# A change to a kernel

A Trainium2 kernel in raw Bass. Each change is traced through the code before it is run; then its result is given, and at the end why.

## The inputs

From the reference program:

~~~python
D_MODEL = 1024
BATCH = 1
SEQ = 256
DEPTH = 2
N_A_LAYERS = DEPTH // 2
N_B_LAYERS = DEPTH - N_A_LAYERS
GLA_HEADS = 4
GLA_KEY_DIM = D_MODEL // 2
GLA_VAL_DIM = D_MODEL
GLA_HK = GLA_KEY_DIM // GLA_HEADS
GLA_HV = GLA_VAL_DIM // GLA_HEADS
GLA_GATE_RANK = 16
GLA_GATE_NORM = 16.0
GLA_CHUNK = 64
A_PROJ = 2 * GLA_KEY_DIM + 2 * GLA_VAL_DIM + GLA_GATE_RANK
SWA_HEAD_DIM = 64
SWA_Q_HEADS = D_MODEL // SWA_HEAD_DIM
SWA_GROUP = 8
SWA_KV_HEADS = SWA_Q_HEADS // SWA_GROUP
WINDOW = 128
BLOCK = 128
KV_PROJ = 2 * SWA_KV_HEADS * SWA_HEAD_DIM
REL_BUCKETS = 32
REL_MAX_DIST = 128
D_FF = 4 * D_MODEL
EPS = 1e-6
NEG = -1e30
DEPTH_2 = 1
GRID_W = 64
HEAD_DIM_A = 128
N_Q_HEADS_A = 8
N_KV_HEADS_A = 2
ROPE_THETA = 10000.0
Q_BLOCK = 128
HEAD_DIM_B = 64
N_HEADS_PER_DIL = 4
DIL_PAIRS = ((128, 1), (512, 4), (2048, 16))
N_HEADS_B = N_HEADS_PER_DIL * len(DIL_PAIRS)
BAND_BLOCK = 64
N_REL_BUCKETS = 32
REL_MAX_DIST_2 = 1024
D_FF_2 = 4 * D_MODEL
D_PLE = 256
NORM_EPS = 1e-6
def setup_inputs(seed=0):
    out = dict(first_inputs(seed))
    for name, value in second_inputs(seed + 1).items():
        if name != "x":
            out[name + "_2"] = value
    return out
def setup_inputs(seed=0):
    import zlib
    import numpy as np
    out = dict(_drawn_inputs(seed))
    spreads = {}
    factors = {'a_onorm': 5.153,
     'kv_norm': 8.0,
     'b_sinks': 6.324,
     'ln_mlp': 3.58,
     'ln_final': 2.669,
     'norm_mix_g_2': 4.493,
     'b_gate_2': 8.0,
     'q_norm_g_2': 8.0,
     'k_norm_g_2': 8.0,
     'norm_ple_g_2': 62.84,
     'norm_mlp_g_2': 3.688}
    for name, (base, spread) in spreads.items():
        noise = np.random.default_rng([zlib.crc32(name.encode()), seed]).standard_normal(out[name].shape)
        drawn = base * np.exp(spread * noise) if base else spread * noise
        out[name] = __import__('jax').numpy.asarray(drawn.astype(out[name].dtype))
    for name, factor in factors.items():
        out[name] = (out[name] * factor).astype(out[name].dtype)
    return out
~~~

## The kernel

This version passes the check below. Parts that the changes do not touch are left out, as marked.

~~~python
from contextlib import ExitStack
import concourse.bass as bass
from concourse import mybir
import numpy as np
ALU = mybir.AluOpType
ACT = mybir.ActivationFunctionType
F32 = mybir.dt.float32
F32R = mybir.dt.float32r
I32 = mybir.dt.int32
AX = mybir.AxisListType.X
T, D, FF = 256, 1024, 4096
EPS = 1e-6
# ... lines 13 to 15 left out
    def then_inc(self, *a):
        return self
# ... lines 18 to 22 left out
class Marks:
    def __init__(self, nc, ctx, banks):
        self.nc, self.ctx, self.banks = nc, ctx, banks
        self.sems, self.value, self.tile, self.blocks = {}, {}, {}, []
# ... lines 27 to 29 left out
        self.n, self.used, self.held, self.met, self.before = {}, {}, {}, {}, {}
# ... lines 31 to 34 left out
    def up(self, name, key=0, step=1):
        self.n[name] = self.n.get(name, 0) + step
        self.value[name, key] = (name, self.n[name])
        return self.sem(name), step
    def up_dma(self, name, key=0):
        return self.up("d_" + name, key, 16)
    def at(self, name, key=0):
        if not self.counted:
            return self.value.get((name, key), (name, 0))
        return self.value[name, key]
    def dma(self, name, key=0):
        return self.at("d_" + name, key)
    def due(self, who, *events):
        for name, v in events:
            if v and self.met.get((who, name), 0) < v:
                self.met[who, name] = v
                yield self.sem(name), v
    def take(self, tile, *ns):
        if not self.counted:
            self.before[tile] = [self.held[n] for n in ns if n in self.held]
            self.used[ns[0]] = self.used.get(ns[0], 0) + 1
            self.tile[tile] = ns[0], self.used[ns[0]], self.before[tile]
            for n in ns:
                self.held[n] = tile
        return self.banks[:, ns[0], :]
    def bank(self, tile):
        return self.banks[:, self.tile[tile][0] if tile in self.tile else 0, :]
# ... lines 62 to 70 left out
    def filled(self, tile):
        return self.sem("ps%d_full" % self.tile[tile][0]), 1
    def emptied(self, tile):
        return self.sem("ps%d_read" % (self.tile[tile][0] if tile in self.tile else 0)), 1
    def full(self, tile):
        b, n, _ = self.tile.get(tile, (0, 0, 0))
        return "ps%d_full" % b, n
    def empty(self, tile):
        b, n, _ = self.tile.get(tile, (0, 0, 0))
        return "ps%d_read" % b, n
# ... lines 81 to 96 left out
        self.S, self.A = S, A
        M, RR, xs = S["M"], S["RR"], S["xs"]
        self.M, self.x, self.xs, self.G, self.RB, self.st = M, S["x"], xs, S["G"], S["RB"], S["st"]
        self.ident, self.raw, self.hi, self.lo = S["ident"], S["raw"], S["hi"], S["lo"]
# ... lines 101 to 104 left out
        self.hT, self.yT = (self.hT2[:, :, 0:T], self.hT2[:, :, T:2 * T]), parts(4096)
# ... lines 106 to 114 left out
        self.V = M[:, 8192:10240].rearrange("p (c n) -> p c n", c=2)
# ... lines 116 to 138 left out
        self.SG = M[:, 6144:8192].rearrange("p (c n) -> p c n", c=2)
# ... lines 140 to 166 left out
LAST = [(0, 0, 512), (1, 0, 512), (0, 512, 1024), (1, 512, 768), (1, 768, 1024)]
GAIN = {0: 0, 1: 16, 2: 8, 3: 24, 4: 76, 5: 48, 6: 56}
def x_ready(K, s, c, n):
    if s == 0:
        return K.dma("x%d" % n)
    if s in (1, 5):
        return K.empty(("pa" if s == 1 else "po", 512 * n, c))
    if s == 3:
        return K.empty(("pr", n, c))
    return K.empty(("dn", {2: 0, 4: 1, 6: 2}[s], n, c))
# ... lines 177 to 180 left out
def tensor_program(pe, K, V):
    A, x, ident = V.A, V.x, V.ident
    hT, yT, uT, oB = V.hT, V.yT, V.uT, V.oB
    turn = {"misc": 0, "acc": 0, "block": 0}
    count = {"qk": 0}
    def misc():
        turn["misc"] += 1
        return 4 + (turn["misc"] - 1) % 4
# ... lines 189 to 195 left out
    def due(*events):
        return K.due("pe", *events)
    def take(tile, *banks):
        b = K.take(tile, *banks)
        for w in due(*K.vacant(tile)):
            pe.wait_ge(*w)
        return b
    def mm(out, lhsT, rhs, start, stop):
        return pe.matmul(out, lhsT, rhs, start=start, stop=stop, skip_group_check=True)
    def tr(out, in_):
        n = in_.shape[0]
        return pe.transpose(out, in_, ident[0:n, 0:n])
# ... lines 208 to 214 left out
    def stand_high(out, j, hi, cols, xT, ks, ready, first):
        for k in ks:
            await_(K.at("w_hi", (0, k // 2) if j == 0 and k < 4 else j), ready(k))
# ... lines 218 to 224 left out
    def weights_stand(out, j, hi, lo, cols, xT, ks, ready, first, last):
        stand_high(out, j, hi, cols, xT, ks, ready, first)
        return stand_low(out, j, lo, cols, xT, ks, last)
    def k_tiles(part):
        return [part[:, k, :] for k in range(part.shape[1])]
    def weights_move(out, j, hi, lo, cols, xT, tok, ks, k0, ready, first, last):
        for k in ks:
            await_(K.at("w_hi", j), ready(k))
# ... lines 233 to 243 left out
        hi = V.hi[:, j % NS, 0:kt * n].rearrange("p (k n) -> p k n", k=kt)
        lo = V.lo[:, j % NS, 0:kt * n].rearrange("p (k n) -> p k n", k=kt)
        return j, hi, lo
    def gemm_a(name, w, c0, n, xT, ready, hook=None, after=None):
        kt = xT[0].shape[1]
        for f in range(0, n, 256):
# ... lines 250 to 271 left out
            t.then_inc(*K.filled(tile))
# ... lines 273 to 276 left out
    def gemm_up(name, w, c0, n, ready, hook=None):
        def part(b, i, j, hi, lo, ks):
            for k in ks:
                await_(K.at("w_hi", j), ready(k))
# ... lines 281 to 286 left out
        for f in range(0, n, 256):
# ... lines 288 to 298 left out
            if not hook:
                t.then_inc(*K.filled(tile))
                K.value["w_used", j] = K.full(tile)
                yield
        for tile, b, j, hi, lo in blocks if hook else []:
            for i in range(2):
                t = part(b, i, j, hi, lo, range(4, 8))
            t.then_inc(*K.filled(tile))
            K.value["w_used", j] = K.full(tile)
            yield
    def gemm_b(name, w, c0, n, xT, ready, pairs=None, short=()):
        xT = xT if isinstance(xT[0], list) else [k_tiles(part) for part in xT]
        kt = len(xT[0])
        for f in range(0, n, 512):
# ... lines 313 to 316 left out
            for k0 in range(0, kt, per):
                j, hi, lo = block(w[k0 * 128:(k0 + per) * 128, c0 + f:c0 + f + m], per, m)
                for c in range(2):
# ... lines 320 to 323 left out
                    t = weights_move(bank[c][:, 0:mc], j, hi, lo, slice(0, mc), xT, slice(c * 128, c * 128 + 128),
                                     range(k0, k0 + per), k0, ready, k0 == 0, k0 + per == kt)
                    if k0 + per == kt:
                        t.then_inc(*K.filled(tile))
                    if c == 0:
                        yield
                if k0 + per == kt:
                    K.value["w_used", j] = K.full(tile)
                else:
                    t.then_inc(*K.up("w_used", j))
                yield
# ... lines 335 to 342 stand in the diff
                for w in due(K.dma("id"), x_ready(K, s, c, k // 4)):
                    pe.wait_ge(*w)
                t = tr(b[:, j * 256 + c * 128:j * 256 + c * 128 + 128], x[:, c, k * 128:k * 128 + 128])
        t.then_inc(*K.filled(tile))
    def norm_early(s):
        norm_turn(s, 0)
        norm_turn(s, 1)
    def norm_rest(s):
# ... lines 351 to 356 stand in the diff
        b = take(tile, misc())
        for w in due(K.at("dg", s), K.at("ones")):
            pe.wait_ge(*w)
        mm(b[:, 0:256], V.S["ones"][:, :], V.S["dg"][:, :, :].rearrange("p c t -> p (c t)"), True, True).then_inc(
            *K.filled(tile))
    def turn_parts(name, src, half, ready):
        for i in range(2):
            k2 = 4 * half + 2 * i
            tile = (name, half, i)
            b = take(tile, misc())
            for w in due(ready):
                pe.wait_ge(*w)
            for j in range(2):
                for c in range(2):
                    t = tr(b[:, j * 256 + c * 128:j * 256 + c * 128 + 128],
                           src[:, c, (k2 + j) * 128:(k2 + j) * 128 + 128])
            t.then_inc(*K.filled(tile))
# ... lines 374 to 381 left out
    def mlp(l, up, down, s, after):
# ... lines 383 to 400 left out
        def last_chunk(c4):
# ... lines 402 to 405 left out
            for n, c in ((0, 0), (0, 1), (1, 0), (1, 1)):
# ... lines 407 to 414 left out
                t.then_inc(*K.filled(("dn", l, n, c)))
            K.value["w_used", blocks[1][0]] = K.full(("dn", l, 1, 1))
# ... lines 417 to 425 left out
    def spin(n):
        for w in due(K.at("ones")):
# ... lines 428 to 440 stand in the diff
    kdt, kt_, qt, VV, AT, ST = V.kdt, V.kt, V.qt, V.V, V.AT, V.ST
    def after_qk(f):
# ... lines 443 to 445 left out
    g = gemm_a(("qk",), W, 0, 1024, hT, h_ready(0), lambda: norm_rest(0), after_qk)
    for _ in range(4):
        next(g)
    run_all((gemm_a(("glr",), W, 3072, 16, hT, h_ready(0)), 1))
    tile = ("g", 1)
    b = take(tile, misc())
    for w in due(K.dma("g16", 6)):
        pe.wait_ge(*w)
    tr(b[:, 0:60], V.M[0:60, 15000:15128]).then_inc(*K.filled(tile))
    tabs, sel = V.S["tabs"], V.S["sel"]
    def line(i):
# ... lines 457 to 465 left out
        t.then_inc(*K.filled(tile))
    def gates():
        for h2 in range(2):
# ... lines 469 to 475 left out
            t.then_inc(*K.filled(tile))
# ... lines 477 to 486 left out
    def attn_gla():
        for h2 in range(2):
# ... lines 489 to 497 left out
            t.then_inc(*K.filled(tile))
            yield
            tile = ("at", h2)
# ... lines 501 to 508 left out
            t.then_inc(*K.filled(tile))
            yield
        v_ready = [K.empty(("v", f, c)) for f in (0, 512) for c in range(2)]
        def states(h2, *chunks):
# ... lines 513 to 515 left out
            for j in range(2):
                h = 2 * h2 + j
                for c, b in zip(chunks, banks_):
# ... lines 519 to 522 left out
                    if j == 1:
                        t.then_inc(*K.filled(("gs", c, h2)))
# ... lines 525 to 531 left out
        for c2 in range(2):
            for h2 in range(2):
# ... lines 534 to 546 left out
                t.then_inc(*K.filled(tile))
# ... lines 548 to 568 left out
    turn_parts("to", V.O, 0, K.at("gated", 0))
    run_all((gg, 1))
    last_use("hT_free", 1)
    project("pa", A["a_w_out"][0], 1, "to", lambda: turn_parts("to", V.O, 1, K.at("gated", 1)))
    mlp(0, A["w_up"][0], A["w_down"][0], 1, 2)
    last_use("mlp_end", 0)
    kvT, oT = yT, yT
    jq, hq, lq = block(A["b_w_q"][0][:, 0:256], 8, 256)
# ... lines 577 to 593 stand in the diff
    t.then_inc(*K.filled(("q2",)))
    K.value["w_used", jq] = K.full(("q2",))
    rows_scale(2)
    kv_part(0, range(4, 8)).then_inc(*K.filled(("kk",)))
    kv_part(1, range(4, 8)).then_inc(*K.filled(("vt",)))
    K.value["w_used", jk] = K.full(("vt",))
    def q_ready(p):
        return K.empty(("q2",) if p < 2 else ("q", p))
    def scores(p):
# ... lines 603 to 606 left out
        for w in due(q_ready(p), K.empty(("kk",))):
# ... lines 608 to 612 left out
        t.then_inc(*K.filled(tile))
    def turned(p):
# ... lines 615 to 623 left out
        t.then_inc(*K.filled(tile))
    def values(p):
# ... lines 626 to 639 left out
        t.then_inc(*K.filled(tile))
    def v_turned():
# ... lines 642 to 646 left out
        t.then_inc(*K.filled(("kv",)))
# ... lines 648 to 660 left out
    def q_products():
        for f in (256, 512, 768):
            j, hi, lo = block(A["b_w_q"][0][:, f:f + 256], 8, 256)
            for i in range(2):
# ... lines 665 to 667 left out
                t.then_inc(*K.filled(tile))
                yield
            K.value["w_used", j] = K.full(tile)
    def projection():
        w, o_parts = A["b_w_out"][0], [k_tiles(part) for part in oT]
        for k0, n in ((0, 0), (0, 1), (4, 0), (4, 1)):
            j, hi, lo = block(w[k0 * 128:k0 * 128 + 512, 512 * n:512 * n + 512], 4, 512)
            for c in range(2):
# ... lines 676 to 682 left out
                if k0:
                    t.then_inc(*K.filled(tile))
# ... lines 685 to 875 left out
    t.then_inc(*K.filled(("pT",)))
# ... lines 877 to 882 left out
    for f in (0, 512):
        bs = acc_pair()
        tiles = [(("pg", i), take(("pg", i), misc() if i == 4 else bs[LAST[i][0]])) + LAST[i]
                 for i in range(5) if LAST[i][1] // 512 * 512 == f]
        for k0 in (0, 4):
            j, hi, lo = block(A["w_ple_gate_2"][0][k0 * 128:k0 * 128 + 512, f:f + 512], 4, 512)
            for tile, b, c, n0, n1 in tiles:
                t = weights_move(b[:, 0:n1 - n0], j, hi, lo, slice(n0 - f, n1 - f), h_parts, slice(c * 128, c * 128 + 128),
                                 range(k0, k0 + 4), k0, ready, k0 == 0, k0 == 4)
                if k0:
                    t.then_inc(*K.filled(tile))
# ... lines 894 to 897 left out
    j, hi, lo = block(A["w_ple_2"][0][:, 768:1024], 2, 256)
    tile = ("pw", 768, 1)
    b = take(tile, misc())
    weights_move(b[:, 0:256], j, hi, lo, slice(0, 256), [k_tiles(part) for part in pT], slice(128, 256), range(2), 0,
                 lambda k: K.empty(("pT",)), True, True).then_inc(*K.filled(tile))
def vector_program(dve, K, V):
    A, M, x, xs, G, RB, st = V.A, V.M, V.x, V.xs, V.G, V.RB, V.st
    S, hT, yT, oB = V.S, V.hT, V.yT, V.oB
# ... lines 906 to 908 left out
    def due(*events):
        return K.due("dve", *events)
    def tt(out, a, b, op):
        return dve.tensor_tensor(out, a, b, op)
# ... lines 913 to 916 left out
    def stt(out, a, s, b, op0, op1):
        return dve.scalar_tensor_tensor(out=out, in0=a, scalar=s, in1=b, op0=op0, op1=op1)
# ... lines 919 to 922 left out
    def lows_to(n):
        while block["lo"] < min(n, len(K.blocks)):
            j = block["lo"]
            block["lo"] += 1
            _, kt, m = K.blocks[j]
            r, h, l = V.raw[:, j % 3, 0:kt * m], V.hi[:, j % NS, 0:kt * m], V.lo[:, j % NS, 0:kt * m]
            half = kt * m // 2
            for w in due(K.at("w_hi", j)):
                dve.wait_ge(*w)
            tt(l[:, 0:half], r[:, 0:half], h[:, 0:half].bitcast(F32), ALU.subtract)
            tt(l[:, half:], r[:, half:], h[:, half:].bitcast(F32), ALU.subtract).then_inc(*K.up("w_lo", j))
    def take(beside=0):
        block["i"] += 1
        lows_to(block["i"] + 1)
    def early():
        lows_to(block["i"] + 2)
# ... lines 939 to 960 left out
    def norm_lows(s, k2, col, lo, hi):
        b = K.bank(("nt", s, k2))
        for j in range(2):
            k = 2 * k2 + j
            t = stt(lo[:, k, :], b[:, j * 256:j * 256 + 256], G[:, col + k:col + k + 1], hi[:, k, :].bitcast(F32),
# ... lines 966 to 971 stand in the diff
        t.then_inc(*(K.up("hT_lo", (s, k2)) if s == 2 else K.emptied(("nt", s, k2))))
    def norm_early(s):
        norm_turn(s, 0)
        norm_turn(s, 1)
    def norm_rest(s):
        for k2 in (2, 3):
            norm_turn(s, k2)
    def kv_lows(*k2s):
        for k2 in k2s:
            for w in due(K.at("kv_hi", k2), K.at("mlp_end", 0)):
                dve.wait_ge(*w)
            norm_lows(2, k2, 32, yT[1], yT[0]).then_inc(*K.emptied(("nt", 2, k2)))
# ... lines 984 to 1004 left out
    def turn_parts(name, half, free):
        for i in range(2):
            tile = (name, half, i)
            k2 = 4 * half + 2 * i
            for w in due(K.at("tp_hi", tile)):
                dve.wait_ge(*w)
            h_, l_ = V.two(yT[0], k2), V.two(yT[1], k2)
            b = K.bank(tile)
            if name == "ty" and half == 0:
                h_, l_ = hT[0][:, k2 + 4:k2 + 6, :], hT[1][:, k2 + 4:k2 + 6, :]
                b = b.rearrange("p (k t) -> p k t", k=2)
            tt(l_, b, h_.bitcast(F32), ALU.subtract).then_inc(*K.emptied(tile))
    def add_x(tile, n, c):
# ... lines 1018 to 1020 left out
        tt(xc, xc, K.bank(tile), ALU.add).then_inc(*K.emptied(tile))
    def add_scaled(tile, n, c, s):
# ... lines 1023 to 1025 left out
        stt(xc, K.bank(tile), st[:, 6 + c:7 + c], xc, ALU.mult, ALU.add).then_inc(*K.emptied(tile))
# ... lines 1027 to 1034 left out
    def mlp(l, s, after):
        state = {"n": 0, "late": []}
        def fill(n):
            tile = ("up", l, n // 2 * 2, n % 2 * 256)
# ... lines 1039 to 1042 left out
            tt(r2, r2, K.pair(tile, T), ALU.add).then_inc(*K.emptied(tile))
            for w in due(K.empty(tile)):
                dve.wait_ge(*w)
            stt(r, r, 0.0, r, ALU.max, ALU.mult).then_inc(*K.up("up_u", (l, n)))
            state["late"].append(n)
        def u_lows():
            for n in state["late"]:
                for w in due(K.at("u_hi", (l, n))):
                    dve.wait_ge(*w)
                tt(V.u_part(n, 1), V.up_r(n), V.u_part(n, 0).bitcast(F32), ALU.subtract).then_inc(*K.up("u_lo", (l, n)))
# ... lines 1053 to 1079 left out
    dve.tensor_copy(G[:, 0:16], K.bank(("g", 0))[:, 0:16]).then_inc(*K.emptied(("g", 0)))
    for w in due(K.empty(("g", 0))):
        dve.wait_ge(*w)
    def first_low(i):
        h = (slice(0, 512), slice(512, 1024), slice(1024, 2048))[i]
        for w in due(K.at("w_hi", (0, i) if i < 2 else 0)):
            dve.wait_ge(*w)
        tt(V.lo[:, 0, h], V.raw[:, 0, h], V.hi[:, 0, h].bitcast(F32), ALU.subtract).then_inc(
            *K.up("w_lo", (0, i) if i < 2 else 0))
    norm_early(0)
    first_low(0)
    first_low(1)
# ... lines 1092 to 1097 stand in the diff
    def ev_qk(f):
        if f == 0:
            diagonals(0)
        if f == 256:
            rows_scale(0)
        for f2 in {0: [], 256: [0, 256]}.get(f, [f]):
# ... lines 1104 to 1106 left out
            stt(M[:, 2 * f2:2 * f2 + 512], K.bank(tile), 128 ** -0.5 if f2 < 512 else 1.0, RB[:, :], ALU.mult,
# ... lines 1108 to 1123 left out
    dve.tensor_copy(G[:, 16:76], K.bank(("g", 1))[:, 0:60]).then_inc(*K.emptied(("g", 1)))
    for w in due(K.empty(("g", 1))):
        dve.wait_ge(*w)
    tt(G[:, 76:84], G[:, 40:48], G[:, 68:76], ALU.mult).then_inc(*K.up("g_both"))
# ... lines 1128 to 1136 left out
    def gates():
# ... lines 1138 to 1150 left out
        stt(e1, bc, -1.0, bc, ALU.mult, ALU.max).then_inc(*K.up("g_abs"))
# ... lines 1152 to 1172 left out
        tt(kd.rearrange("p (g t) -> p g t", t=64), b3, b3[:, :, 63:64].broadcast_to([128, 16, 64]),
           ALU.subtract).then_inc(*K.up("g_rest"))
# ... lines 1175 to 1188 left out
    def ev_gate(f, m, c):
# ... lines 1190 to 1192 left out
        stt(V.GT[:, c, f:f + m], K.bank(tile), st[:, 4 + c:5 + c], xs[:, c, 0:512], ALU.mult, ALU.mult).then_inc(
            *K.emptied(tile))
    def attn_gla():
        for h2 in range(2):
            yield
            tile = ("at", h2)
# ... lines 1199 to 1239 left out
        gain = S["onorm"].rearrange("p (a n) -> p a n", a=1).broadcast_to([128, 2, 256])
# ... lines 1241 to 1273 left out
    gg = gemm_b(1024, 8, ev_gate)
    for _ in range(6):
        next(gg)
# ... lines 1277 to 1284 stand in the diff
    mlp(0, 1, 2)
    m_free = K.empty(("dn", 0, 1, 1))
    oT = yT
    kv_lows(0, 1)
    take()
    norm_rest(2)
# ... lines 1291 to 1297 stand in the diff
    for w in due(K.full(("kk",)), m_free, *rb(2)):
        dve.wait_ge(*w)
    for g in range(2):
        for half in range(2):
# ... lines 1302 to 1307 stand in the diff
        pp = K.pair(("sc", p), 384)
        s, c = V.sw_s(p), cc(p)
        for w in due(K.full(("sc", p)), K.dma("bias1", 7), *rb(2), *([K.full(("pt", p - 3))] if p >= 3 else [])):
            dve.wait_ge(*w)
        stt(s[:, :, 0:128], pp[:, :, 0:128], st[:, 6:7], V.BS[:, 2 * p:2 * p + 2, 128:256], ALU.mult, ALU.add)
        stt(s[:, :, 128:384], pp[:, :, 128:384], st[:, 7:8], V.BS[:, 2 * p:2 * p + 2, :], ALU.mult,
            ALU.add).then_inc(*K.emptied(("sc", p)))
# ... lines 1315 to 1337 left out
    def lows(p):
        for w in due(K.at("pv_hi", p)):
            dve.wait_ge(*w)
        tt(oT[1][:, p, :], K.bank(("pv", p))[:, 0:256], oT[0][:, p, :].bitcast(F32), ALU.subtract).then_inc(
# ... lines 1342 to 1359 left out
    at = 0
# ... lines 1361 to 1393 left out
    def ev_q(f):
# ... lines 1395 to 1397 left out
        stt(M[:, 2 * f:2 * f + 512], K.bank(tile), 0.125, RB[:, :], ALU.mult, ALU.mult).then_inc(*K.emptied(tile))
    def rope():
        s = st[:, 32:64]
        for c in range(2):
# ... lines 1402 to 1406 left out
            dve.tensor_reduce(s[:, 0:10], V.RT.rearrange("p (h d) -> p h d", d=128), AX, ALU.add).then_inc(
# ... lines 1408 to 1437 left out
            tt(X, X, V.RT, ALU.add).then_inc(*K.up("rope", c))
# ... lines 1439 to 1465 left out
    def di_lows(p):
        tile = ("do", p)
        for w in due(K.at("di_hi", p)):
            dve.wait_ge(*w)
        tt(oB[1][:, p, :], K.bank(tile)[:, 0:256], oB[0][:, p, :].bitcast(F32), ALU.subtract).then_inc(*K.emptied(tile))
# ... lines 1471 to 1473 left out
        for w in due(K.full(tile), K.at("rstd", 4)):
# ... lines 1475 to 1498 left out
    def fu_lows(h):
# ... lines 1500 to 1502 left out
        tt(oA[1][:, h, :], K.bank(tile)[:, 0:256], oA[0][:, h, :].bitcast(F32), ALU.subtract).then_inc(*K.emptied(tile))
    def attentions():
# ... lines 1505 to 1528 left out
        di_lows(0)
        yield
        fu_shares(0)
        fu_max(1)
        yield
# ... lines 1534 to 1544 stand in the diff
        fu_max(4)
        yield
        fu_shares(4)
# ... lines 1548 to 1561 left out
    def ev_ga(f, m, c):
# ... lines 1563 to 1565 left out
        stt(V.SA[:, c, f:f + m], K.bank(tile), st[:, 4 + c:5 + c], V.BG[:, f:f + m], ALU.mult, ALU.add).then_inc(
            *K.emptied(tile))
    def ev_gb(f, m, c):
# ... lines 1569 to 1571 left out
        stt(V.SB[:, c, f:f + m], K.bank(tile), st[:, 4 + c:5 + c], V.BG2[:, f:f + m], ALU.mult, ALU.add).then_inc(
# ... lines 1573 to 1582 left out
    def ev_ya(f, m, c):
# ... lines 1584 to 1591 left out
        tt(m_, m_, s, ALU.add).then_inc(*K.up("mix", f if c else (f, 0)))
# ... lines 1593 to 1608 left out
    tt(pT[1].rearrange("p k t -> p (k t)"), K.bank(("pT",)), pT[0].rearrange("p k t -> p (k t)").bitcast(F32),
       ALU.subtract).then_inc(*K.emptied(("pT",)))
# ... lines 1611 to 1613 left out
    early()
# ... lines 1615 to 1619 left out
    def add(i):
        c, n0, n1 = LAST[i]
        s, xc, n = V.SG[:, c, n0:n1], x[:, c, n0:n1], n0 // 512
        for w in due(K.empty(("pg", i)), K.full(("pw", 768, 1)) if i == 4 else K.empty(("pw", 512 * n, c))):
            dve.wait_ge(*w)
        d = step(tt(s, s, K.bank(("pw", 768, 1))[:, 0:256] if i == 4 else V.PW[:, c, n0:n1], ALU.mult))
        for w in due(d, K.full(("nt", 6, 3)), x_ready(K, 6, c, n)):
            dve.wait_ge(*w)
# ... lines 1628 to 1636 stand in the diff
    add(1)
    take()
# ... lines 1639 to 1646 stand in the diff
                             ALU.add, st[:, 44:45]).then_inc(*K.up("end_last"))
    gain(1, 1)
# ... lines 1649 to 1658 stand in the diff
    block = {"i": 0, "hi": 0}
    count = {"qk": 0}
    own = {"n": 0}
    def due(*events):
        return K.due("act", *events)
    def actf(out, in_, f, **k):
        return act.activation(out, in_, f, **k)
    def copy(out, in_, **k):
        return act.activation(out, in_, ACT.Copy, **k)
# ... lines 1668 to 1671 left out
    def highs_to(n):
        while block["hi"] < min(n, len(K.blocks)):
# ... lines 1674 to 1678 left out
            copy(V.hi[:, j % NS, 0:kt * m], V.raw[:, j % 3, 0:kt * m]).then_inc(*K.up("w_hi", j))
    def take(beside=0):
        i = block["i"]
        block["i"] += 1
        highs_to(i + 3 - beside)
    def early():
        highs_to(block["i"] + 3)
# ... lines 1686 to 1707 left out
    def norm_highs(s, k2, col, hi):
        b = K.bank(("nt", s, k2))
        for j in range(2):
            k = 2 * k2 + j
# ... lines 1712 to 1717 stand in the diff
    def norm_early(s):
        norm_turn(s, 0)
        norm_turn(s, 1)
    def norm_rest(s):
        for k2 in (2, 3):
            norm_turn(s, k2)
    def kv_highs(*k2s):
        for k2 in k2s:
            for w in due(K.at("hT_lo", (2, k2)), K.at("u_free", (0, 6))):
                act.wait_ge(*w)
            norm_highs(2, k2, 32, yT[0]).then_inc(*K.up("kv_hi", k2))
# ... lines 1729 to 1734 left out
    def turn_parts(name, half, free):
        for i in range(2):
            tile = (name, half, i)
            for w in due(K.full(tile), *free):
                act.wait_ge(*w)
            k2, b = 4 * half + 2 * i, K.bank(tile)
            if name == "ty" and half == 0:
                t = copy(hT[0][:, k2 + 4:k2 + 6, :], b.rearrange("p (k t) -> p k t", k=2))
            else:
                t = copy(V.two(yT[0], k2), b)
            t.then_inc(*K.up("tp_hi", tile))
# ... lines 1746 to 1753 left out
    def mlp(l, s, after, m_free, u_free):
        state = {"n": 0}
        def fill(n):
            tile = ("up", l, n // 2 * 2, n % 2 * 256)
# ... lines 1758 to 1761 left out
            copy(r.rearrange("p (i t) -> p i t", i=2), low).then_inc(*K.up("up_low", (l, n)))
            for w in due(K.at("up_u", (l, n)), *(u_free if n < 4 else [K.at("u_free", (l, n // 2 - 2))])):
                act.wait_ge(*w)
            copy(V.u_part(n, 0), r).then_inc(*K.up("u_hi", (l, n)))
# ... lines 1766 to 1773 left out
            run_all((gemm_a(512, evac), 1))
            take()
            take()
# ... lines 1777 to 1795 stand in the diff
    squares(0, *all_x(K, 0))
    def ev_qk(f):
        count["qk"] += 1
# ... lines 1799 to 1803 left out
    def gates():
# ... lines 1805 to 1808 left out
        d = step(actf(e1, e1, ACT.Exp, scale=-1.0))
# ... lines 1810 to 1818 left out
        actf(V.kt, bc, ACT.Exp, scale=-1.0).then_inc(*K.up("g_ek"))
        for w in due(K.at("g_rest")):
            act.wait_ge(*w)
        actf(kd, kd, ACT.Exp, scale=-1.0).then_inc(*K.up("g_ekd"))
# ... lines 1823 to 1827 left out
    def ev_v(f, m, c):
        for w in due(K.full(("v", f, c)), K.at("rstd", 0)):
            act.wait_ge(*w)
        copy(V.V[:, c, f:f + m], K.bank(("v", f, c)), scale=st[:, 4 + c:5 + c]).then_inc(*K.emptied(("v", f, c)))
    last_gate = []
    def ev_gate(f, m, c):
# ... lines 1834 to 1836 left out
        actf(xs[:, c, 0:512], K.bank(tile), ACT.Sigmoid, scale=st[:, 4 + c:5 + c]).then_inc(*K.up("gt_sig", (f, c)))
        last_gate.append(K.empty(tile))
    def attn_gla():
        for h2 in range(2):
# ... lines 1841 to 1843 left out
            copy(V.kdt[:, h2 * 512:h2 * 512 + 512], K.bank(tile)).then_inc(*K.emptied(tile))
# ... lines 1845 to 1848 left out
        for c2 in range(2):
            for h2 in range(2):
# ... lines 1851 to 1853 left out
                copy(V.O[:, c2, h2 * 512:h2 * 512 + 512], K.bank(tile)).then_inc(*K.emptied(tile))
# ... lines 1855 to 1887 left out
    copy(M[:, 0:512], K.bank(("q2",))).then_inc(*K.emptied(("q2",)))
# ... lines 1889 to 1891 left out
    copy(V.VT, K.bank(("vt",))[:, 0:256]).then_inc(*K.emptied(("vt",)))
# ... lines 1893 to 1904 left out
    def turned(p):
# ... lines 1906 to 1908 left out
        copy(V.sw_v(p), K.pair(tile, 384)).then_inc(*K.emptied(tile))
    def highs(p):
        for w in due(K.full(("pv", p))):
            act.wait_ge(*w)
        copy(oT[0][:, p, :], K.bank(("pv", p))[:, 0:256]).then_inc(*K.up("pv_hi", p))
# ... lines 1914 to 1949 left out
        for w in due(K.full(tile), K.at("rstd", 4)):
# ... lines 1951 to 1989 left out
    def fu_exp(h):
# ... lines 1991 to 1994 left out
        for c in range(2):
            t = actf(s[:, c * 256:c * 256 + 256], b[:, c * 256:c * 256 + 256], ACT.Exp, bias=v[:, 2 + c:3 + c],
                     scale=V.q_scale(h, 1)[:, c:c + 1], accum_out=v[:, 4 + c:5 + c])
        t.then_inc(*K.emptied(tile))
    def fu_turned(h):
# ... lines 2000 to 2002 left out
        copy(V.fu_p(h), K.bank(tile)).then_inc(*K.emptied(tile))
    def fu_highs(h):
# ... lines 2005 to 2007 left out
        copy(oA[0][:, h, :], K.bank(tile)[:, 0:256]).then_inc(*K.up("fu_hi", h))
# ... lines 2009 to 2091 left out
    copy(oB[0].rearrange("p k t -> p (k t)"), K.bank(("pT",))).then_inc(*K.up("pT_hi"))
    mlp(2, 5, 6, K.full(("ty", 1, 1)), [K.empty(("po", 512, 1))])
    def ev_pw(f, m, c):
# ... lines 2095 to 2098 left out
        copy(V.PW[:, c, f:f + n], K.bank(tile)[:, 0:n]).then_inc(*K.emptied(tile))
# ... lines 2100 to 2106 left out
    def sig(i):
        c, n0, n1 = LAST[i]
        for w in due(K.full(("pg", i)), K.at("rstd", 6)):
            act.wait_ge(*w)
        actf(V.SG[:, c, n0:n1], K.bank(("pg", i))[:, 0:n1 - n0], ACT.Sigmoid, scale=st[:, 4 + c:5 + c]).then_inc(
            *K.emptied(("pg", i)))
    def square(i):
        c, n0, n1 = LAST[i]
        for w in due(K.at("x_end", i)):
            act.wait_ge(*w)
        actf(V.PW[:, c, n0:n1], x[:, c, n0:n1], ACT.Square, scale=1.0 / 32, accum_out=st[:, 40 + i:41 + i]).then_inc(
            *K.up("end_sq", i))
    take()
    take()
# ... lines 2121 to 2126 stand in the diff
    sig(3)
# ... lines 2128 to 2134 stand in the diff
        copy(s, s, scale=st[:, 48 + c:49 + c]).then_inc(*K.up("y_first", (c, n)))
    for w in due(K.at("y_first", (1, 1))):
        act.wait_ge(*w)
    act.dma_start(A["out"][0, 128:256, 512:1024], V.SG[:, 1, 512:1024]).then_inc(*K.up_dma("out", 3))
def pool_program(pool, K, V):
    A, M, st, S = V.A, V.M, V.st, V.S
    def due(*events):
        return K.due("pool", *events)
# ... lines 2143 to 2146 left out
    def tt(out, a, b, op):
        return pool.tensor_tensor(out, a, b, op)
    def rstd(s, at, *events):
        for w in due(K.at("ssq_a", s), K.at("ssq_d", s), *events):
            pool.wait_ge(*w)
        ts(st[:, 2:4], st[:, 0:2], 1.0 / D, EPS, ALU.mult, ALU.add).then_inc(*K.up("mean", s))
# ... lines 2153 to 2155 left out
    def eighth(s):
        for w in due(K.at("rstd", s)):
            pool.wait_ge(*w)
        ts(st[:, 6:8], st[:, 4:6], 0.125, None, ALU.mult, None).then_inc(*K.up("p8", s))
    def squared(s):
        for w in due(K.at("rstd", s)):
# ... lines 2162 to 2167 left out
    memset("ones", S["ones"][:, :], 1.0)
    memset("tab_end", S["tab"][32:33, :], -1e30)
    memset("half", S["half_"][:, :], -0.5)
# ... lines 2171 to 2180 stand in the diff
        pool.wait_ge(*w)
    for i in range(4):
        n, a, h = (8, 0, 16) if i == 0 else (16, 64 + 64 * i, 4)
# ... lines 2184 to 2192 left out
    ts(st[:, 16:24], st[:, 8:16], 1.0 / 256, EPS, ALU.mult, ALU.add).then_inc(*K.up("mean", "o"))
# ... lines 2194 to 2196 left out
    rstd(1, 4).then_inc(*K.up("rstd", 1))
    squared(1)
    rstd(2, 4).then_inc(*K.up("rstd", 2))
# ... lines 2200 to 2203 left out
    for p in range(8):
# ... lines 2205 to 2208 left out
        tt(c[:, 8:12].rearrange("p (b h) -> p b h", b=2), c[:, 4:8].rearrange("p (b h) -> p b h", b=2), skb,
           ALU.add).then_inc(*K.up("sw_sink", p))
    rstd(3, 4).then_inc(*K.up("rstd", 3))
# ... lines 2212 to 2222 left out
    rstd("4a", 32).then_inc(*K.up("rstd", "4a"))
    rstd("4b", 34).then_inc(*K.up("rstd", "4b"))
    for w in due(K.at("rstd", "4b")):
        pool.wait_ge(*w)
    tt(st[:, 4:6], st[:, 32:34], st[:, 34:36], ALU.mult).then_inc(*K.up("rstd", 4))
    eighth(4)
    for c in range(2):
# ... lines 2230 to 2232 left out
        ts(s[:, 10:20], s[:, 0:10], 1.0 / 128, EPS, ALU.mult, ALU.add).then_inc(*K.up("mean", ("ro", c)))
# ... lines 2234 to 2242 left out
    rstd(5, 4).then_inc(*K.up("rstd", 5))
    squared(5)
    rstd(6, 4).then_inc(*K.up("rstd", 6))
    for c in range(2):
        for w in due(K.at("end_sq", c)):
            pool.wait_ge(*w)
        ts(st[:, 52 + c:53 + c], st[:, 40 + c:41 + c], EPS, None, ALU.add, None).then_inc(*K.up("end_sum", c))
    for c, i in ((0, 2), (1, 3)):
        for w in due(K.at("end_sum", c), K.at("end_sq", i)):
            pool.wait_ge(*w)
        tt(st[:, 52 + i:53 + i], st[:, 52 + c:53 + c], st[:, 40 + i:41 + i], ALU.add).then_inc(*K.up("end_sum%d" % c, 0))
    for c, at in ((0, 54), (1, 44)):
        for w in due(K.at("end_sum0") if c == 0 else K.at("end_last")):
            pool.wait_ge(*w)
        tt(st[:, 48 + c:49 + c], st[:, at:at + 1], S["half_"][:, 0:1], ALU.pow).then_inc(*K.up("rstd", ("end", c)))
def sync_program(sp, K, V):
    A, S, M = V.A, V.S, V.M
    state = {"block": 0}
    def due(*events):
        return K.due("sp", *events)
    def load(name, key, out, in_, *events):
        for w in due(*events):
            sp.wait_ge(*w)
        sp.dma_start(out, in_).then_inc(*K.up_dma(name, key))
    def weights_to(n):
        while state["block"] < min(n, len(K.blocks)):
            j = state["block"]
            state["block"] += 1
            src, kt, m = K.blocks[j]
            for w in due(*([K.at("w_lo", j - 3)] if j >= 3 else [])):
                sp.wait_ge(*w)
            dst = V.raw[:, j % 3, 0:kt * m].rearrange("p (k n) -> p k n", k=kt)
            sp.dma_start(dst, src.rearrange("(k p) n -> p k n", p=128)).then_inc(*K.up_dma("w%d" % (j % 3), j))
# ... lines 2276 to 2278 left out
    for n in range(2):
        load("x%d" % n, 0, V.x[:, :, n * 512:n * 512 + 512], xd[:, :, n * 512:n * 512 + 512])
        w = K.blocks[0][0][512 * n:512 * n + 512, :] if K.blocks else A["a_w_in"][0][0:512, 0:256]
# ... lines 2282 to 2288 stand in the diff
        load("g16", i, M[n:n + k, 15000:15128], rows(A[name]))
        n += k
    load("gk2", 0, S["gk2"][:, :], A["a_w_gk2"][0])
# ... lines 2292 to 2298 stand in the diff
    weights_to(7)
    for i in range(2):
        load("scr1", i, bass.AP(tensor=A["scr1"].tensor, offset=8 * i * (16 * 400 + 1),
                                ap=[[16 * 400 + 1, 8], [400, 16], [1, 383]]), M[:, 14336:14719], K.empty(("br", 0)))
    for g in range(3):
        if g < 2:
            weights_to(8 + g)
        load("scr2", g, bass.AP(tensor=A["scr2"].tensor, offset=4 * g * 528,
                                ap=[[12 * 528 + 1, 16], [528, 4], [1, 511]]),
             M[0:64, 14848 + 512 * g:15359 + 512 * g], K.empty(("br", g + 1)))
    for n in range(2):
# ... lines 2310 to 2321 stand in the diff
    weights_to(109)
    load("bg", 0, V.BG, spread(A["b_gate_2"][:, 0:1024]), K.at("rope", 1))
    weights_to(113)
    load("bg", 1, V.BG2, spread(A["b_gate_2"][:, 1024:2048]), K.full(("dt", 3, 1)))
    weights_to(117)
    load("p", 0, V.PT, A["p_2"][0, 0].rearrange("(c p) n -> p c n", p=128), K.full(("fv", 7)))
# ... lines 2328 to 2336 stand in the diff
def build(nc, A):
    with ExitStack() as ctx:
        def sb(name, shape, dt=F32):
            return ctx.enter_context(nc.sbuf_tensor(name, shape, dt))
        A = dict(A)
        A["scr1"] = nc.dram_tensor("scr1", (16, 16, 400), F32, kind="Internal").ap()
        A["scr2"] = nc.dram_tensor("scr2", (16, 12, 528), F32, kind="Internal").ap()
        S = {
            "raw": sb("raw", [128, 3, SLOT]), "hi": sb("whi", [128, NS, SLOT], F32R),
            "lo": sb("wlo", [128, NS, SLOT], F32R),
            "M": sb("M", [128, 18432]), "RR": sb("RR", [128, 9216], F32R), "x": sb("x", [128, 2, D]),
            "xs": sb("xs", [128, 2, D]), "ident": sb("ident", [128, 128]), "rope": sb("rope", [128, 512]),
            "scan": sb("scan", [128, 256]), "mask": sb("mask", [128, 128], I32),
            "G": sb("G", [128, 84]), "ones": sb("ones", [128, 128]), "dg": sb("dg", [128, 2, 128]),
            "RB": sb("RB", [128, 512]), "tab": sb("tab", [33, 28]),
            "st": sb("st", [128, 64]), "cc": sb("cc", [128, 96]), "ebl": sb("ebl", [128, 16]),
# ... lines 2353 to 2368 left out
        banks = ctx.enter_context(nc.psum_tensor("ps", [128, 8, 512], F32))
        V = Views(S, A)
        K = Marks(nc, ctx, banks)
# ... lines 2372 to 2378 left out
        K.counted = True
# ... lines 2380 to 2427 left out
def kernel(**inputs):
# ... lines 2429 to 2431 left out
    arrays, A = {}, {}
# ... lines 2433 to 2436 left out
    for name, a in arrays.items():
        A[name[3:]] = nc.dram_tensor(name, a.shape, mybir.dt.from_np(a.dtype), kind="ExternalInput").ap()
    A["out"] = nc.dram_tensor("out_0", (1, T, D), F32, kind="ExternalOutput").ap()
# ... lines 2440 to 2442 left out
~~~

## The check

Each version is built for the chip and then run in the instruction-level simulator with its race detector on. The run must end, and the outputs must be finite and agree with the reference within bounds. A version can fail by a data race, a semaphore race, a deadlock, NaN or inf, wrong values, a read of memory that it has not written, or a refusal by the build. The simulator fills memory that was never written with NaN and refuses most reads of bytes that still belong to an earlier tile. The race detector takes semaphore waits and drains, with what follows from them, as order. Queue order serves between TensorE's matmuls and transposes, except in the row-tile case below; on another engine it does not order a compute instruction's write after an earlier compute instruction's read, whatever the distance. It also counts as data races, when nothing orders them, two engines on one PSUM bank and 32-partition quadrant, reads included; two matmuls from different row tiles of one tiling mode into one bank and quadrant; and two Pool instructions in which different Q7 cores both read or both write the same 16 partitions, the cores being counted from each operand's start partition. A wait on an engine's compute instruction covers its earlier compute instructions. Most reads of SBUF or PSUM bytes last written under another tensor's name are refused, padding included.

## Change 1, to the kernel above

~~~diff
--- before.py
+++ after.py
@@ -335,8 +335,17 @@
     def last_use(name, key):
         K.value[name, key] = K.at("w_used", turn["block"] - 1)
     def norm_turn(s, k2):
+        if s == 0:
+            for k in (2 * k2, 2 * k2 + 1):
+                b = take(("n0", k), (k + 4) % 8)
+                for c in range(2):
+                    for w in due(K.dma("id"), x_ready(K, 0, c, k // 4)):
+                        pe.wait_ge(*w)
+                    t = tr(b[:, c * 128:c * 128 + 128], x[:, c, k * 128:k * 128 + 128])
+                t.then_inc(*K.filled(("n0", k)))
+            return
         tile = ("nt", s, k2)
-        b = take(tile, 2 * (k2 - 2) if s in (0, 1, 2, 3, 5) and k2 > 1 else 4 + k2 if s == 2 else misc())
+        b = take(tile, 2 * (k2 - 2) if s in (1, 2, 3, 5) and k2 > 1 else 4 + k2 if s == 2 else misc())
         for j in range(2):
             k = 2 * k2 + j
             for c in range(2):
@@ -351,6 +360,8 @@
         for k2 in (2, 3):
             norm_turn(s, k2)
     def h_ready(s):
+        if s == 0:
+            return lambda k: K.empty(("n0", k))
         return lambda k: K.empty(("nt", s, k // 2)) if s != 2 else K.at("hT_lo", (2, k // 2))
     def rows_scale(s):
         tile = ("rbt", s)
@@ -428,13 +439,12 @@
             pe.wait_ge(*w)
         for _ in range(n):
             mm(K.banks[:, 3, 0:128], V.S["ones"][:, :], V.S["ones"][:, :], True, True)
-    spin(6)
+    spin(7)
     tile = ("g", 0)
     b = take(tile, 0)
     for w in due(K.dma("id"), K.dma("g0")):
         pe.wait_ge(*w)
     tr(b[:, 0:16], V.M[0:16, 0:128]).then_inc(*K.filled(tile))
-    spin(2)
     norm_early(0)
     spin(4)
     W = A["a_w_in"][0]
@@ -577,17 +587,18 @@
     jk, hk, lk = block(A["w_kv"], 8, 256)
     cols = [slice(0, 128), slice(128, 256)]
     q_bank = take(("q2",), 6)
-    k_bank, v_bank = take(("kk",), 7), take(("vt",), 3)
+    k_bank = take(("kk",), 7)
     def q_part(i, ks):
         return weights_stand(q_bank[:, 256 * i:256 * i + 256], jq, hq, lq, cols[i], hT, ks, h_ready(2),
                              i == 0 and ks[0] == 0, ks[-1] == 7)
     def kv_part(i, ks):
-        return weights_stand((k_bank, v_bank)[i][:, 0:256], jk, hk, lk, cols[i], kvT, ks,
+        return weights_stand((v_bank if i else k_bank)[:, 0:256], jk, hk, lk, cols[i], kvT, ks,
                              lambda k: K.empty(("nt", 2, k // 2)), ks[0] == 0, ks[-1] == 7)
     q_part(0, range(4))
     norm_rest(2)
     q_part(1, range(4))
     kv_part(0, range(4))
+    v_bank = take(("vt",), 3)
     kv_part(1, range(4))
     q_part(0, range(4, 8))
     t = q_part(1, range(4, 8))
@@ -966,6 +977,13 @@
                     ALU.mult, ALU.subtract)
         return t
     def norm_turn(s, k2):
+        if s == 0:
+            for k in (2 * k2, 2 * k2 + 1):
+                for w in due(K.at("h0_hi", k)):
+                    dve.wait_ge(*w)
+                stt(hT[1][:, k, :], K.bank(("n0", k))[:, 0:256], G[:, k:k + 1], hT[0][:, k, :].bitcast(F32), ALU.mult,
+                    ALU.subtract).then_inc(*K.emptied(("n0", k)))
+            return
         for w in due(K.at("hT_hi", (s, k2))):
             dve.wait_ge(*w)
         t = norm_lows(s, k2, GAIN[s], hT[1], hT[0])
@@ -1092,6 +1110,7 @@
     norm_rest(0)
     first_low(2)
     block["lo"] = 1
+    lows_to(2)
     squares(0, *all_x(K, 0))
     bc, e1, qt, kt_, kd, O, ST, AT = V.bc, V.e1, V.qt, V.kt, V.kd, V.O, V.ST, V.AT
     ev = {}
@@ -1277,8 +1296,9 @@
         next(attn, None)
         next(attn, None)
     run_all((attn, 1))
+    early()
+    turn_parts("to", 0, None)
     next(gg)
-    turn_parts("to", 0, None)
     run_all((gg, 1))
     gated()
     project("pa", 1, lambda: turn_parts("to", 1, None))
@@ -1291,7 +1311,6 @@
     squares(2, *xs_free(2), *all_x(K, 2))
     kv_lows(2, 3)
     diagonals(2)
-    take()
     for w in due(K.full(("rbt", 2))):
         dve.wait_ge(*w)
     dve.tensor_copy(RB[:, 0:256], K.bank(("rbt", 2))[:, 0:256]).then_inc(*K.emptied(("rbt", 2)))
@@ -1302,6 +1321,7 @@
             t = tt(V.KT[64 * half:64 * half + 64, g, :], K.bank(("kk",))[64 * g:64 * g + 64, 0:256],
                    RB[64 * g:64 * g + 64, 0:256], ALU.mult)
     t.then_inc(*K.emptied(("kk",)))
+    take()
     def cc(p):
         return S["cc"][:, 32 * (p % 3):32 * (p % 3) + 32]
     def soft(p):
@@ -1534,11 +1554,11 @@
         fu_shares(1)
         yield
         fu_max(2)
-        yield
         fu_lows(0)
+        di_lows(1)
+        yield
         fu_shares(2)
         fu_max(3)
-        di_lows(1)
         yield
         fu_lows(1)
         fu_shares(3)
@@ -1628,9 +1648,9 @@
         tt(xc, xc, s, ALU.add).then_inc(*K.up("x_end", i))
     def gain(c, n):
         h = slice(512 * n, 512 * n + 512)
-        for w in due(K.at("x_end", 4 if n else c), K.dma("fin")):
-            dve.wait_ge(*w)
-        tt(V.SG[:, c, h], x[:, c, h], M[:, h], ALU.mult).then_inc(*K.up("x_gain", (c, n)))
+        for w in due(K.at("x_end", (4 if c else 2) if n else c), K.at("fin_ps") if n else K.dma("fin")):
+            dve.wait_ge(*w)
+        tt(V.SG[:, c, h], x[:, c, h], K.bank(("pg", 0)) if n else M[:, h], ALU.mult).then_inc(*K.up("x_gain", (c, n)))
     take()
     take()
     add(0)
@@ -1639,8 +1659,10 @@
     gain(0, 0)
     gain(1, 0)
     take()
-    for i in (2, 3, 4):
-        add(i)
+    add(2)
+    add(3)
+    gain(0, 1)
+    add(4)
     for w in due(K.at("x_end", 4), K.at("end_sum1")):
         dve.wait_ge(*w)
     dve.tensor_tensor_reduce(V.PW[:, 1, 768:1024], x[:, 1, 768:1024], x[:, 1, 768:1024], 1.0 / D, st[:, 55:56], ALU.mult,
@@ -1649,10 +1671,6 @@
     for w in due(K.at("rstd", ("end", 1)), K.at("x_gain", (1, 0))):
         dve.wait_ge(*w)
     ts(V.SG[:, 1, 0:512], V.SG[:, 1, 0:512], st[:, 49:50], None, ALU.mult, None).then_inc(*K.up("y_end", (1, 0)))
-    for w in due(K.at("rstd", ("end", 0)), K.at("x_end", 2)):
-        dve.wait_ge(*w)
-    stt(V.SG[:, 0, 512:1024], x[:, 0, 512:1024], st[:, 48:49], M[:, 512:1024], ALU.mult, ALU.mult).then_inc(
-        *K.up("y_end", (0, 1)))
 def scalar_program(act, K, V):
     A, M, x, xs, G, st, S = V.A, V.M, V.x, V.xs, V.G, V.st, V.S
     hT, yT, oB = V.hT, V.yT, V.oB
@@ -1712,6 +1730,12 @@
             t = copy(hi[:, k, :], b[:, j * 256:j * 256 + 256], scale=G[:, col + k:col + k + 1])
         return t
     def norm_turn(s, k2):
+        if s == 0:
+            for k in (2 * k2, 2 * k2 + 1):
+                for w in due(K.full(("n0", k)), K.empty(("g", 0))):
+                    act.wait_ge(*w)
+                copy(hT[0][:, k, :], K.bank(("n0", k))[:, 0:256], scale=G[:, k:k + 1]).then_inc(*K.up("h0_hi", k))
+            return
         for w in due(K.full(("nt", s, k2)), gains_ready(K, s), *([K.at("hT_free", s)] if s else [])):
             act.wait_ge(*w)
         norm_highs(s, k2, GAIN[s], hT[0]).then_inc(*K.up("hT_hi", (s, k2)))
@@ -1777,19 +1801,12 @@
         take()
         take(1)
         norm_early(after)
-    def first_high(i):
-        h = slice(512 * i, 512 * i + 512)
-        for w in due(K.dma("w_first")):
-            act.wait_ge(*w)
-        copy(V.hi[:, 0, h], V.raw[:, 0, h]).then_inc(*K.up("w_hi", (0, i)))
+    act.dma_start(M[0:16, 0:128], A["ln_mix"].rearrange("a (k p) -> (a k) p", p=128)).then_inc(*K.up_dma("g0"))
     act.dma_start(S["ident"][:, :], A["c_ident"]).then_inc(*K.up_dma("id"))
-    act.dma_start(M[0:16, 0:128], A["ln_mix"].rearrange("a (k p) -> (a k) p", p=128)).then_inc(*K.up_dma("g0"))
     for w in due(K.at("ones")):
         act.wait_ge(*w)
     copy(st[:, 63:64], S["ones"][:, 0:1])
     norm_early(0)
-    first_high(0)
-    first_high(1)
     norm_rest(0)
     block["hi"] = 1
     highs_to(2)
@@ -2121,6 +2138,9 @@
     for i in range(2):
         sig(i)
         square(i)
+    for w in due(K.empty(("pg", 0)), K.dma("fin")):
+        act.wait_ge(*w)
+    copy(K.bank(("pg", 0)), M[:, 512:1024]).then_inc(*K.up("fin_ps"))
     take()
     take()
     sig(2)
@@ -2128,7 +2148,7 @@
     square(2)
     sig(4)
     square(3)
-    for c, n in ((0, 0), (1, 1)):
+    for c, n in ((0, 0), (0, 1), (1, 1)):
         s = V.SG[:, c, 512 * n:512 * n + 512]
         for w in due(K.at("rstd", ("end", c)), K.at("x_gain", (c, n))):
             act.wait_ge(*w)
@@ -2171,10 +2191,11 @@
     memset("scan_all", S["scan"][:, :], 1.0)
     memset("scan_one", S["scan"][:, :].rearrange("p (c t) -> p c t", t=64)[:, :, 0:1], 0.0)
     pool.memset(V.AT, 0.0).then_inc(*K.up("at_zero"))
-    for w in due(K.dma("w0", 0)):
-        pool.wait_ge(*w)
-    pool.tensor_copy(V.hi[:, 0, 1024:2048], V.raw[:, 0, 1024:2048]).then_inc(*K.up("w_hi_p"))
-    K.value["w_hi", 0] = K.at("w_hi_p")
+    for i, h in enumerate((slice(0, 512), slice(512, 1024), slice(1024, 2048))):
+        for w in due(K.dma("w0", 0) if i == 2 else K.dma("w_first")):
+            pool.wait_ge(*w)
+        pool.tensor_copy(V.hi[:, 0, h], V.raw[:, 0, h]).then_inc(*K.up("w_hi_p", i))
+        K.value["w_hi", (0, i) if i < 2 else 0] = K.at("w_hi_p", i)
     rstd(0, 4).then_inc(*K.up("rstd", 0))
     eighth(0)
     for w in due(K.dma("tab", 1)):
@@ -2282,7 +2303,7 @@
         load("w0" if n else "w_first", 0, V.raw[:, 0, 1024 * n:1024 * n + 1024].rearrange("p (k n) -> p k n", k=4),
              w.rearrange("(k p) n -> p k n", p=128))
     state["block"] = 1
-    weights_to(4)
+    weights_to(3)
     n = 0
     for i, (name, k) in enumerate((("ln_mlp", 16), ("kv_norm", 8), ("norm_mix_g_2", 8), ("norm_mlp_g_2", 8),
                                    ("norm_ple_g_2", 8), ("a_b_gk", 4), ("ln_final", 8))):
@@ -2292,7 +2313,9 @@
     load("tab", 0, S["tab"][0:32, 0:16], A["rel_table"])
     load("tab", 1, S["tab"][0:32, 16:28], A["rel_bias_2"])
     load("sel", 0, S["sel"], A["c_sel"])
+    weights_to(4)
     load("msk", 0, S["mask"][:, :], A["c_mask"])
+    weights_to(6)
     for i, (dst, name) in enumerate((("onorm", "a_onorm"), ("qg", "q_norm_g_2"), ("kg", "k_norm_g_2"),
                                      ("sink", "b_sinks"))):
         load("bc", i, S[dst], spread(A[name]))
@@ -2310,12 +2333,12 @@
         load("rope", 2 * n, S["cos"][:, n, :], A["c_cos"][n * 128:n * 128 + 128, :], K.full(("gate", 1)))
         load("rope", 2 * n + 1, S["sin"][:, n, :], A["c_sin"][n * 128:n * 128 + 128, :])
     for a in range(8):
-        weights_to(20 + a)
+        weights_to(20 + 3 * a)
         load("bias1", a, V.BS[16 * a:16 * a + 16], bass.AP(tensor=A["scr1"].tensor, offset=127 - 16 * a, ap=[
             [16 * 400, 16], [400, 16], [1, 256]]), K.dma("scr1", 1), K.full(("to", 1, 1)))
     weights_to(60)
     for a in range(8):
-        weights_to(61 + a)
+        weights_to(61 + 3 * a)
         load("bias2", a, V.BB[16 * a:16 * a + 16], bass.AP(tensor=A["scr2"].tensor, offset=127 - 16 * a, ap=[
             [12 * 528, 16], [528, 12], [1, 384]]), K.dma("scr2", 2), K.empty(("pr", 1, 1)))
     load("lnf", 0, M[:, 0:1024], spread(A["ln_final"]))
@@ -2328,9 +2351,9 @@
     weights_to(127)
     load("fin", 0, M[:, 0:1024], spread(A["final_norm_g_2"]), K.full(("pT",)))
     weights_to(len(K.blocks))
-    for c, n in ((0, 0), (1, 0), (0, 1)):
+    for c, n in ((0, 0), (0, 1), (1, 0)):
         load("out", 2 * c + n, A["out"][0, c * 128:c * 128 + 128, n * 512:n * 512 + 512],
-             V.SG[:, c, n * 512:n * 512 + 512], K.at("y_end" if c or n else "y_first", (c, n)))
+             V.SG[:, c, n * 512:n * 512 + 512], K.at("y_end" if c else "y_first", (c, n)))
     for name, n in K.n.items():
         if name.startswith("d_"):
             sp.wait_ge(K.sem(name), n)
~~~

### Trace

1. Hunks in order.
- PE `norm_turn`: s=0 gets eight tiles `("n0", k)` in bank `(k+4)%8` and makes no `misc()` call.
- `h_ready(0)` waits on `empty(("n0", k))`.
- `spin` counts, bank 3.
- `take(("vt",), 3)` moves after `kv_part(0, range(4))`.
- DVE `norm_turn` s=0: waits `h0_hi`, empties `n0`.
- DVE `lows_to(2)` added.
- DVE `early()`; `turn_parts("to", 0)` ahead of `next(gg)`.
- DVE `take()` moves behind the `kk` evacuation (two hunks).
- `fu_lows(0)`, `di_lows(1)` move across a yield.
- `gain` reads the bank of `("pg", 0)` for n=1; `gain(0, 1)` replaces the `y_end (0,1)` stt (three hunks).
- ACT `norm_turn` s=0: new semaphore `h0_hi`.
- `first_high` removed; `g0` and `id` DMAs swapped.
- ACT copy of `M[:, 512:1024]` into PSUM, `fin_ps`; three `y_first` halves.
- Pool makes all three highs of block 0.
- SP: `weights_to` positions, bias pacing, order of output stores.

2. The `n0` banks. k=0..3 give banks 4,5,6,7 and k=4..7 give 0,1,2,3. Can two engines meet on one bank? PE fills, ACT waits `K.full(("n0", k))`, and DVE waits `h0_hi` = k+1 and increments `emptied` once. Bank 0 held `("g", 0)`, and `take` waits on `K.vacant(tile)` (body left out). Bank 3 receives `spin`, whose last printed call, `spin(4)`, precedes `norm_rest(0)`. The Trainium skill, "PSUM — Partial Sum Buffer", states that matmuls start and complete in program order, so the k=7 transposes land after the spins, and ACT reads only after the fill.

3. Operands of those instructions. ACT reads `G[:, k:k+1]` after `K.empty(("g", 0))`, the increment on the DVE copy into `G[:, 0:16]`; `GAIN[0]` is 0, so the columns match. DVE waits on the same event before `norm_early(0)`. The stt has one PSUM input and shapes [128, 256]. PE reads `hT[.][:, k, :]` after `empty(("n0", k))`, which follows both the high and the low write.

4. Does `norm_rest(0)` take a bank that the open `qk` tile holds? It runs as a hook in `gemm_a` and now claims 0..3 instead of 0 and 2. The bank choice of `gemm_a` is left out. If it is `misc()`, the first call now returns 4, whose tile `("n0", 0)` is the one `ready(0)` waits on anyway.

5. The rotation. Two `misc()` calls vanish, so later `misc()` banks shift by 2 mod 4. Among `misc()` tiles alone the spacing is unchanged. Against pinned banks it matters at `rows_scale(2)`: bank 7 holds `("kk",)` half accumulated, and landing there would wait on a tile that PE fills later. Banks 4 and 5 are released by `kv_lows(0, 1)`, and bank 6 by ACT after `filled(("q2",))`, which PE has already issued. The calls that fix the phase are left out; one phase in four would hang.

6. Block 0 highs on Pool. `w_first` loads `raw[:, 0, 0:1024]` and `w0` loads 1024:2048. i=0 (0:512) and i=1 (512:1024) wait `w_first`; i=2 waits `w0`. `w_hi_p` counts 1,2,3, mapped to keys (0,0), (0,1), 0, which are the keys `stand_high` and `first_low` ask for. All three copies span partitions 0..127 on both operands, so each Q7 core keeps its own 16. The wait removed with `first_high` was `w_first`, and ACT no longer reads that load. Block 3 overwrites raw slot 0 after `w_lo` 0, issued by `first_low(2)` behind `w_hi_p` = 3.

7. `lows_to(2)` waits `w_hi` 1. ACT issues it in `highs_to(2)` directly after `norm_rest(0)`, which needs PE fills that, as far as DVE goes, depend only on work placed earlier. `weights_to(3)` still supplies block 1, so this wait can be met.

8. `early()` before `turn_parts("to", 0)`. After n takes ACT has called `highs_to((n-1)+3)` = n+2, and DVE asks `lows_to(n+2)`: the same blocks, provided `beside` is 0 there. PE runs `turn_parts("to", V.O, 0, ...)` before `run_all((gg, 1))`, and so does DVE, now also ahead of `next(gg)`. ACT's lines for this stretch are left out.

9. The moved DVE `take()`. The take after `kv_lows(0, 1)` makes count n and `lows_to(n+1)`, covering jq = n-1 and jk = n. So `kk` fills without the moved take, which serves only the block after jk and is reached once `full(("kk",))` arrives. The later `take(("vt",), 3)` only delays a vacancy wait, and `v_bank` is bound before `kv_part(1, ...)` evaluates it.

10. The `attentions` reorder. `fu_lows(0)` and `di_lows(1)` carry their own waits (`di_hi` printed), so the risk is a cycle through a PE or ACT step that needs later DVE work. The PE and ACT schedules for it are left out.

11. The copy into `("pg", 0)`. It overwrites what `sig(0)` read on the same engine; `K.empty(("pg", 0))` is the increment on `sig(0)`, which orders it, and `K.dma("fin")` covers the source. An fp32 ScalarE write to PSUM is legal by the access table of the page cited in step 2. The only later readers printed are `gain(0, 1)` and `gain(1, 1)` on DVE, behind `fin_ps`. Does PE retake the bank? After f=0 it takes a second `acc_pair()` and two `misc()` banks in 4..7. `acc_pair` is left out; `turn["acc"]` exists as a counter.

12. The tail. `gain(0, 1)` writes `SG[:, 0, 512:1024]`, last read by `add(2)`, and waits `x_end` 2, the increment on that read. `gain(1, 1)` waits `x_end` 4, covering `add(3)`. `x_gain` runs (0,0)=1, (1,0)=2, (0,1)=3, (1,1)=4. ACT scales (0,1) by `st[:, 48:49]` after `rstd ("end", 0)` and `x_gain` 3, giving x·gain·rstd as the removed stt did. `y_first` counts 1,2,3; SP waits 1, 2, then `y_end (1,0)`, and ACT waits 3 before its own store. All four quarters of `out` are stored. `fin_ps` is issued before `sig(2)`, so DVE cannot block ACT there.

13. SP pacing. `weights_to(4)` waits `w_lo` 0, and `weights_to(6)` waits `w_lo` 1 and 2; these come from the first two `qk` blocks and the `glr` block, and the printed code for them uses neither `msk` nor `bc`. For `bias1`, a=0 gives 20 and a=7 gives 41, needing `w_lo` 37. Counting blocks of at most 2048 elements per partition: `qk` 0, 1, 3 and 4, `glr` 2, v 5-8, gate 9-12, `pa` 13-16, first MLP 17-48, jq = 49. `soft` needs `bias1` only after 49. For `bias2`, a=7 gives 82, inside the second MLP (58-89), ahead of its users; `lnf` follows it, still within that MLP and behind the wait on `empty(("pr", 1, 1))`.

14. Weighing. No printed line gives an unordered access, an illegal operand or a certain cycle. Open points, all on lines left out: the `misc()` phase at `rows_scale(2)`, the `qk` bank against 0..3, and the `attentions` reorder, each a possible deadlock; then reuse of the `("pg", 0)` bank, a possible race. The riskiest new access is the ACT write into that bank, closed by `due(K.empty(("pg", 0)), K.dma("fin"))` before it and `K.at("fin_ps")` after it. The version is expected to pass.

Verdict before the run: it passes the check (chance of passing: 64 in 100).

### Result

The version passed the check. It also gave the right result on a Trainium2 chip.

## Why change 1 passed

A near version failed with a data race:

~~~text
PsumBankConflict: PSUM bank conflict (core 0): DVE READ(ps) and the earlier Activation READ(ps) both use PSUM bank 4, partitions 0-31, and nothing orders them: the earlier instruction is Activation instruction #5 and engine DVE is only synchronized with Activation instructions through #4.
Prior Instruction I-7515 : ACT Activation out=[dt.float32r@RR_set+512:[[9216, 128], [1, 256]]] in=[dt.float32@ps_set+2304:[[4096, 128], [1, 256]], 0, dt.float32@G_set+1:[[84, 128], [1, 1]], 0] func=ActivationFunctionType.Copy  update:S[h0_hi]++1
[cut]
~~~

From that version to this one (the hunks that bear on the fault; one other is left out):

~~~diff
--- before.py
+++ after.py
@@ -336,6 +336,15 @@
         K.value[name, key] = K.at("w_used", turn["block"] - 1)
     def norm_turn(s, k2):
+        if s == 0:
+            for k in (2 * k2, 2 * k2 + 1):
+                b = take(("n0", k), (k + 4) % 8)
+                for c in range(2):
+                    for w in due(K.dma("id"), x_ready(K, 0, c, k // 4)):
+                        pe.wait_ge(*w)
+                    t = tr(b[:, c * 128:c * 128 + 128], x[:, c, k * 128:k * 128 + 128])
+                t.then_inc(*K.filled(("n0", k)))
+            return
         tile = ("nt", s, k2)
-        b = take(tile, 2 * (k2 - 2) if s in (0, 1, 2, 3, 5) and k2 > 1 else 4 + k2 if s == 2 else misc())
+        b = take(tile, 2 * (k2 - 2) if s in (1, 2, 3, 5) and k2 > 1 else 4 + k2 if s == 2 else misc())
         for j in range(2):
             k = 2 * k2 + j
@@ -970,11 +979,9 @@
     def norm_turn(s, k2):
         if s == 0:
-            b = K.bank(("nt", 0, k2))
-            for j in range(2):
-                k = 2 * k2 + j
+            for k in (2 * k2, 2 * k2 + 1):
                 for w in due(K.at("h0_hi", k)):
                     dve.wait_ge(*w)
-                stt(hT[1][:, k, :], b[:, j * 256:j * 256 + 256], G[:, k:k + 1], hT[0][:, k, :].bitcast(F32), ALU.mult,
-                    ALU.subtract).then_inc(*(K.emptied(("nt", 0, k2)) if j else K.up("h0_lo", k)))
+                stt(hT[1][:, k, :], K.bank(("n0", k))[:, 0:256], G[:, k:k + 1], hT[0][:, k, :].bitcast(F32), ALU.mult,
+                    ALU.subtract).then_inc(*K.emptied(("n0", k)))
             return
         for w in due(K.at("hT_hi", (s, k2))):
@@ -1724,12 +1731,12 @@
         return t
     def norm_turn(s, k2):
+        if s == 0:
+            for k in (2 * k2, 2 * k2 + 1):
+                for w in due(K.full(("n0", k)), K.empty(("g", 0))):
+                    act.wait_ge(*w)
+                copy(hT[0][:, k, :], K.bank(("n0", k))[:, 0:256], scale=G[:, k:k + 1]).then_inc(*K.up("h0_hi", k))
+            return
         for w in due(K.full(("nt", s, k2)), gains_ready(K, s), *([K.at("hT_free", s)] if s else [])):
             act.wait_ge(*w)
-        if s == 0:
-            for j in range(2):
-                k = 2 * k2 + j
-                copy(hT[0][:, k, :], K.bank(("nt", 0, k2))[:, j * 256:j * 256 + 256], scale=G[:, k:k + 1]).then_inc(
-                    *K.up("h0_hi", k))
-            return
         norm_highs(s, k2, GAIN[s], hT[0]).then_inc(*K.up("hT_hi", (s, k2)))
     def norm_early(s):
~~~

The most fragile place is the finer handover for s=0, where DVE waits per k on `K.at("h0_hi", k)` instead of per pair. The deciding rule is in the Trainium skill, "PSUM — Partial Sum Buffer", and the message applies it: two engines on one bank and quadrant collide, read against read and at disjoint columns too.

In the near version k=0 and k=1 shared the bank of `("nt", 0, 0)`. The prior instruction reads `ps_set+2304` = 4·512 + 256 with `G_set+1`, so it is the ACT copy of k=1 from columns 256:512 of bank 4. The DVE instruction is cut from the message. It is likely the k=0 stt on columns 0:256, whose wait on `h0_hi` = 1 covers only the k=0 copy.

The passing version holds through `take(("n0", k), (k + 4) % 8)`. Each k has its own bank, so the wait on `h0_hi` = k+1 covers the single ACT read of that bank, while ACT goes on in the next one. The kernel before the change shared a bank between two k as well, but it incremented `hT_hi` once, after both copies in `norm_highs`. The near version on a chip: not run.

The trace in hindsight. Step 2 decided it: it listed banks 4,5,6,7,0,1,2,3 for k=0..7, asked whether two engines meet on one, and closed the question with the chain fill, `h0_hi`, `emptied`. Step 14 ranked the `("pg", 0)` copy as riskier, though the near failure lies in the `n0` handover. Steps 2 (`K.vacant`), 4, 5, 8, 10 and 11 rested on left-out lines; the block numbers in steps 9 and 13 were inferred, not printed. The run ended with no race reported, which settles the `misc()` phase at `rows_scale(2)`, the `qk` bank, the `attentions` reorder and the reuse of the `("pg", 0)` bank.

To carry over. When a handover between ScalarE and VectorE reading PSUM is made finer, check that the semaphore the second engine waits on covers every access of the first engine to that bank and quadrant that nothing else orders, not only the same columns. Between those two engines, a wait per slice is safe when each slice has its own bank and the wait covers every access of the first engine to that bank that nothing else orders.
